# A change to a kernel

A Trainium2 kernel in raw Bass. Each change is traced through the code before it is run; then its result is given, and at the end why.

## The inputs

From the reference program:

~~~python
D_MODEL = 1024
BATCH = 1
SEQ = 256
DEPTH = 2
DEC_BATCH = 1
DEC_SEQ = 256
PAST_LEN = 128
N_EVEN = (DEPTH + 1) // 2
N_ODD = DEPTH // 2
ALPHA = (2.0 * DEPTH) ** 0.25
BETA = (8.0 * DEPTH) ** -0.25
LN_EPS = 1e-5
D_FF = 2816
CONV_W = 4
CONV_PAD_LEFT = 2
ML_WIDTH = D_MODEL
ML_HEADS = 4
ML_DH = ML_WIDTH // ML_HEADS
ML_QKV_BLOCK = 4
ML_NBLK = ML_WIDTH // ML_QKV_BLOCK
ML_CHUNK = 128
LRU_WIDTH = D_MODEL
LRU_BLOCKS = 16
LRU_BDIM = LRU_WIDTH // LRU_BLOCKS
LRU_C = 8.0
HG_HEADS = 8
HG_DH = 128
HG_WIDTH = HG_HEADS * HG_DH
HG_CHUNK = 16
RET_HEADS = 4
RET_DK = 256
RET_DV = 256
RET_QK_WIDTH = RET_HEADS * RET_DK
RET_WIDTH = RET_HEADS * RET_DV
RET_CHUNK = 128
ROPE_BASE = 10000.0
EVEN_SIZES = [ML_WIDTH, ML_WIDTH, LRU_WIDTH, LRU_WIDTH]
ODD_SIZES = [HG_WIDTH] * 5 + [RET_QK_WIDTH, RET_QK_WIDTH, RET_WIDTH, RET_WIDTH]
EVEN_IN = sum(EVEN_SIZES)
ODD_IN = sum(ODD_SIZES)
kernel_name = 'hybrid_bidir_mlstm_rglru_hgrn2_retnet_encoder'
~~~

The reference program's inputs, by name, type and shape:

~~~text
x_prompt: float32 [1, 256, 1024]
x_sample: float32 [1, 256, 1024]
ffn_a_w_in: float32 [2, 1024, 5632]
ffn_a_w_out: float32 [2, 2816, 1024]
ffn_b_w_in: float32 [2, 1024, 5632]
ffn_b_w_out: float32 [2, 2816, 1024]
ln_g: float32 [2, 3, 1024]
ln_b: float32 [2, 3, 1024]
ev_w_in: float32 [1, 1024, 4096]
ev_w_out: float32 [1, 2048, 1024]
ml_conv_w: float32 [1, 4, 1024]
ml_conv_b: float32 [1, 1024]
ml_wq: float32 [1, 256, 4, 4]
ml_wk: float32 [1, 256, 4, 4]
ml_wv: float32 [1, 256, 4, 4]
ml_w_ig: float32 [1, 2, 3072, 4]
ml_b_ig: float32 [1, 2, 4]
ml_w_fg: float32 [1, 2, 3072, 4]
ml_b_fg: float32 [1, 2, 4]
ml_norm_g: float32 [1, 1024]
lru_conv_w: float32 [1, 4, 1024]
lru_conv_b: float32 [1, 1024]
lru_w_a: float32 [1, 2, 16, 64, 64]
lru_b_a: float32 [1, 2, 1024]
lru_w_x: float32 [1, 2, 16, 64, 64]
lru_b_x: float32 [1, 2, 1024]
lru_lambda: float32 [1, 2, 1024]
od_w_in: float32 [1, 1024, 9216]
od_w_out: float32 [1, 2048, 1024]
hg_lb_logits: float32 [2, 1024]
hg_norm_g: float32 [1, 1024]
ret_norm_g: float32 [1, 1024]
~~~

## The kernel

This version passes the check below. Parts that the changes do not touch are left out, as marked.

~~~python
from contextlib import ExitStack
import concourse.bass as bass
import numpy as np
from concourse import mybir
F32 = mybir.dt.float32
F32R = mybir.dt.float32r
U8 = mybir.dt.uint8
ALU = mybir.AluOpType
ACT = mybir.ActivationFunctionType
P = 128
SEQS, L = 2, 256
T = SEQS * L
SB = L // P
NB = SEQS * SB
D = 1024
KD = D // P
FF = 2816
FT = FF // P
KH = FT // 2
# ... lines 20 to 22 left out
IN_SLOTS, OUT_SLOTS = 2 * FT, 2 * KD
EV_SLOTS, OD_SLOTS = 5 * KD, 10 * KD
NH = 4
HT = 2
HG = 8
LEVELS = 7
BY_ACT = (0, 1, 3, 4, 6, 7)
LOW_DVE = (4, 7)
PAD = 3
VEC = {}
for _name, _n in (("ln_g", 6 * KD), ("ln_b", 6 * KD), ("ml_cw", 4 * KD), ("ml_cb", KD), ("ml_g", KD),
                  ("lru_cw", 4 * KD), ("lru_cb", KD), ("b_a", 2 * KD), ("b_x", 2 * KD), ("lam", 2 * KD),
                  ("lb", 2 * KD), ("hg_g", KD), ("ret_g", KD)):
    VEC[_name] = sum(n for _, n in VEC.values()), _n
NV = sum(n for _, n in VEC.values())
CON = {}
for _name, _n in (("ident", P), ("mean_d", P), ("mean_256", P), ("mean_128", P), ("ones", P),
                  ("tri", 2 * L), ("bd", 32)):
    CON[_name] = sum(n for _, n in CON.values()), _n
NC = sum(n for _, n in CON.values())
NO = 2 * L + NH * 3 * P
def build(nc, a):
    off = [(nc.sbuf_base + 63) // 64 * 64]
    def at(name, shape, dt, where):
        return nc.alloc_sbuf_tensor_at(name, shape, dt, offset=where)
# ... lines 48 to 52 left out
    def sb(name, shape, dt=F32, area=off):
        t = at("sb_" + name, shape, dt, area[0])
        area[0] += size(shape, dt)
        assert area[0] <= nc.sbuf_usable_end, (name, area[0], nc.sbuf_usable_end)
        return t
    w4 = sb("w4", [P, 3, KD, 4])
    wg = sb("wg", [P, 3 * KD, 4, NH])
    off[0] = (off[0] + 511) // 512 * 512
    x = sb("x", [P, KD, T])
    xh = sb("xh", [P, KD, T], F32R)
    xl = sb("xl", [P, KD, T], F32R)
# ... lines 64 to 69 stand in the diff
    gb = sb("gb", [NH, 4])
    sel = sb("sel", [NH, NH, P])
    sp = sb("sp", [P, 3, 2 * KD])
# ... lines 73 to 78 stand in the diff
    negM = sb("negM", [NH, 2, T], F32, ev_area)
    thr = sb("thr", [NH, 2, T], F32, ev_area)
    free = (max(odd_area[0], ev_area[0]) + 511) // 512 * 512
    fa = [free]
    hh = sb("hh", [P, FT, T], F32R, fa)
    hl = sb("hl", [P, FT, T], F32R, fa)
    sg = sb("sg", [P, 2, T], F32, fa)
    hf = sb("hf", [P, 2, T], F32, fa)
    lt = at("sb_lt", [P, 4, T], F32, fa[0] - 4 * T * 4)
    mask_f = at("sb_mask_f", [P, LEVELS, P], F32, fa[0] - LEVELS * P * 4)
    ma = [free]
    yhA = sb("yhA", [P, KD, T], F32R, ma)
    ylA = sb("ylA", [P, KD, T], F32R, ma)
    yB = ma[0]
    yhB = sb("yhB", [P, KD, T], F32R, ma)
    ylB = sb("ylB", [P, KD, T], F32R, ma)
    q_all = at("sb_q_all", [P, KD, T], F32, free)
    k_all = at("sb_k_all", [P, KD, T], F32, free + KD * T * 4)
# ... lines 97 to 103 left out
    bd = sb("bd", [P, 3, P], F32, e0)
    assert e0[0] <= ev_area[0]
    e1 = [va[0]]
    gf = at("sb_gf", [NH, 2, T], F32, ev_area[0] - 2 * T * 4)
# ... lines 108 to 127 left out
    gst = at("sb_gst", [P, KD, T], F32, yB + KD * T * 4)
    vst = at("sb_vst", [P, KD, NB, P], F32, yB)
# ... lines 130 to 134 left out
    KQ = sb("KQ", [P, 2, 2, T], F32, ha)
# ... lines 136 to 143 left out
    rv, hrs, hsq = hi_, ks, ho
# ... lines 145 to 154 left out
    def cn(name):
        o, n = CON[name]
        return con[:, o:o + n]
    def vc(name, i, n=1):
        return vec[:, bass.ds(VEC[name][0] + i, n)]
    ident, tri = cn("ident"), cn("tri")
# ... lines 161 to 170 left out
    with ExitStack() as ctx:
        ps = ctx.enter_context(nc.psum_tensor("ps", [P, 8, T], F32))
        def sem(name):
            return ctx.enter_context(nc.semaphore("s_" + name))
        const_in, odd_in, out_done = sem("const_in"), sem("odd_in"), sem("out_done")
        x_in = [sem(f"x_in{k}") for k in range(KD)]
        raw_in, bd_in = [sem("raw_in0"), sem("raw_in1")], sem("bd_in")
        hi_done, lo_done, w_used = sem("hi_done"), sem("lo_done"), sem("w_used")
# ... lines 179 to 184 stand in the diff
        scaled = sem("scaled")
        silu_done, glu_done, h_done = sem("silu_done"), sem("glu_done"), sem("h_done")
        um_zero, u_ev, c_lin, c_done, bd_done = sem("um_zero"), sem("u_ev"), sem("c_lin"), sem("c_done"), sem("bd_done")
        q_mm, k_mm, v_mm, q_ev, k_ev, v_ev = (sem(n) for n in ("q_mm", "k_mm", "v_mm", "q_ev", "k_ev", "v_ev"))
        vt_mm, vt_ev, gates_mm, gtok_ev, rows_mm = (sem(n) for n in ("vt_mm", "vt_ev", "gates_mm", "gtok_ev", "rows_mm"))
        rows_a, g_done, marg_done, thr_done, gT_mm, gT_ev = (
            sem(n) for n in ("rows_a", "g_done", "marg_done", "thr_done", "gT_mm", "gT_ev"))
        mb_mm, part_in, qk_mm, t_done, e_done, s_done = (
            sem(n) for n in ("mb_mm", "part_in", "qk_mm", "t_done", "e_done", "s_done"))
        den_mm, abs_done, dmax_done, att_done, z_done = (
            sem(n) for n in ("den_mm", "abs_done", "dmax_done", "att_done", "z_done"))
        pv_mm, hv_done, hmean_mm, hcen_done, hsq_done = (
            sem(n) for n in ("pv_mm", "hv_done", "hmean_mm", "hcen_done", "hsq_done"))
        hvar_mm, hvar_in, hrstd_done = sem("hvar_mm"), sem("hvar_in"), sem("hrstd_done")
        mix_done = sem("mix_done")
        lzero, lu_ev, lx_done, lg_mm, gelu_done, lt_done = (
            sem(n) for n in ("lzero", "lu_ev", "lx_done", "lg_mm", "gelu_done", "lt_done"))
        la_done, lw_done, lsq_done, lix_done = (
            sem(n) for n in ("la_done", "lw_done", "lsq_done", "lix_done"))
        a_sig, a_i, a_q, a_kq, a_g, a_vt_mm, a_vt = (
            sem(n) for n in ("a_sig", "a_i", "a_q", "a_kq", "a_g", "a_vt_mm", "a_vt"))
        a_diag_mm, a_diag, a_cp, a_lv_mm, a_up, a_pred = (
            sem(n) for n in ("a_diag_mm", "a_diag", "a_cp", "a_lv_mm", "a_up", "a_pred"))
        a_off_mm, a_off, a_pv, a_sq, a_var, a_vin, a_rstd = (
            sem(n) for n in ("a_off_mm", "a_off", "a_pv", "a_sq", "a_var", "a_vin", "a_rstd"))
        r_q, r_k, rv_ev, rg_ev, rvt_mm, rvt_ev, rqk_mm, ratt_done, rz_ev, rz_done = (
            sem(n) for n in ("r_q", "r_k", "rv_ev", "rg_ev", "rvt_mm", "rvt_ev", "rqk_mm", "ratt_done", "rz_ev",
                             "rz_done"))
        kinds = ["ffn", "even", "ffn", "ffn", "odd", "ffn"]
        own = {"ffn": IN_SLOTS, "even": EV_SLOTS, "odd": OD_SLOTS}
        outs = {"ffn": OUT_SLOTS, "even": KD, "odd": KD}
        stages = []
        for kind in kinds:
            n0 = sum(own[k] + outs[k] for k, _, _ in stages)
            stages.append((kind, n0, sum(k == "ffn" for k, _, _ in stages)))
        MIX_EVEN, MIX_ODD = NH + KD, HG + NH
        EV_U, EV_M, EV_G = (lambda t: 3 * t), (lambda t: 3 * t + 1), (lambda t: 3 * t + 2)
        EV_Z = {(0, 0): 24, (0, 1): 25, (1, 0): 30, (1, 1): 31, (2, 0): 34, (2, 1): 35, (3, 0): 36, (3, 1): 37}
        ROW_BANKS = (3, 4, 5, 7)
        LRU_BANKS, QKV_BANKS = (5, 3, 4, 7), (1, 0, 5)
        EV_F = (26, 27, 28, 29, 32, 33, 38, 39)
        OD_R = 5 + 7 * HG - 1
# ... lines 227 to 232 left out
        class Slot:
            def __init__(self, n0, i, per, j):
                self.half, self.par = n0 // 2 + (per // 2) * i + j // 2, j % 2
                self.n = 2 * self.half + self.par
        block = ctx.enter_context(nc.Block())
        @block.sync
        def _(sync):
            def load(src, kt, sl):
                sync.wait_ge(hi_done, sl.n + 1)
                sync.wait_ge(lo_done, sl.n + 1)
                sync.dma_start(raw[:, sl.par, 0:kt * P], src).then_inc(raw_in[sl.par], 16)
            def stream(w, first, n, kt, n0, begun=False):
                if begun:
                    load(slot_of(w, first + 1), kt, Slot(n0, 0, 2, 1))
                with sync.Fori(int(begun), n // 2) as i:
                    for j in range(2):
                        load(slot_of(w, first + 2 * i + j), kt, Slot(n0, i, 2, j))
            def slot_of(w, n):
                return w[bass.ds(n, 1), :, :].rearrange("a p c -> (a p) c")
            load(slot_of(a["w_in"], 0), KD, Slot(0, 0, 2, 0))
            for k in range(KD):
                sync.dma_start(x[:, k, :], a["x_in"][k, :, :]).then_inc(x_in[k], 16)
            for kind, n0, fi in stages:
                if kind == "ffn":
                    stream(a["w_in"], fi * IN_SLOTS, IN_SLOTS, KD, n0, begun=n0 == 0)
                    stream(a["w_out"], fi * OUT_SLOTS, OUT_SLOTS, KH, n0 + IN_SLOTS)
                elif kind == "even":
                    for t in range(KD):
                        for j in (EV_U(t), EV_M(t), EV_G(t)):
                            load(slot_of(a["w_ev"], j), KD, Slot(n0, 0, 2, j))
# ... lines 263 to 271 left out
                    stream(a["w_evo"], 0, KD, KD, n0 + EV_SLOTS)
                else:
                    sync.wait_ge(mix_done, MIX_EVEN)
                    sync.dma_start(odc[:], a["odc"]).then_inc(odd_in, 16)
                    stream(a["w_od"], 0, OD_SLOTS, KD, n0)
                    stream(a["w_odo"], 0, KD, KD, n0 + OD_SLOTS)
# ... lines 278 to 280 left out
                    sync.wait_ge(x_act, len(BY_ACT) * (len(stages) - 1) + by_act)
                else:
                    sync.wait_ge(x_dve, (KD - len(BY_ACT)) * (len(stages) - 1) + k + 1 - by_act)
                sync.dma_start(a["out"][k, :, :], x[:, k, :]).then_inc(out_done, 16)
            sync.wait_ge(out_done, 16 * KD)
        @block.gpsimd
        def _(pool):
            pool.sem_inc(lo_done, 2)
            for t, name in ((con, "con"), (vec, "vec"), (mask_f, "pmask"), (w4, "w4"), (wg, "wg"), (gb, "gb"), (sel, "sel")):
                pool.dma_start(t[:], a[name]).then_inc(const_in, 16)
            def lo(kt, sl):
                pool.wait_ge(hi_done, sl.n + 3)
                n = kt * P
                pool.tensor_tensor(wl[:, sl.par, 0:n], raw[:, sl.par, 0:n], wh[:, sl.par, 0:n].bitcast(F32),
                                   ALU.subtract).then_inc(lo_done, 1)
            def los(n, kt, n0, last, begun=False):
                if begun:
                    lo(kt, Slot(n0, 0, 2, 2))
                with pool.Fori(int(begun), n // 2 - 1) as i:
                    for j in range(1, 3):
                        lo(kt, Slot(n0, i, 2, j))
                lo(kt, Slot(n0, n // 2 - 1, 2, 1))
                if last:
                    lo(last, Slot(n0, n // 2 - 1, 2, 2))
            def low_of_x(n):
                for k in range(KD):
                    if k not in LOW_DVE:
                        pool.wait_ge(xh_done, KD * n + k + 1)
                        pool.tensor_tensor(xl[:, k, :], x[:, k, :], xh[:, k, :].bitcast(F32),
                                           ALU.subtract).then_inc(xl_pool, 1)
            lo(KD, Slot(0, 0, 2, 0))
            low_of_x(0)
            lo(KD, Slot(0, 0, 2, 1))
            for st, (kind, n0, fi) in enumerate(stages):
                more = st < len(stages) - 1
                if kind == "ffn":
                    los(IN_SLOTS, KD, n0, KH, begun=True)
                    los(OUT_SLOTS, KH, n0 + IN_SLOTS, KD if more else 0)
                elif kind == "even":
                    los(EV_SLOTS, KD, n0, KD, begun=True)
                    los(KD, KD, n0 + EV_SLOTS, KD if more else 0)
                else:
                    los(OD_SLOTS, KD, n0, KD, begun=True)
                    los(KD, KD, n0 + OD_SLOTS, KD if more else 0)
                if more:
                    lo(KD, Slot(stages[st + 1][1], 0, 2, 1))
                    low_of_x(st + 1)
        @block.tensor
        def _(pe):
            pe.sem_inc(w_used, 2)
            def proj(bank, kt, sl, rh, rl, start=True, stop=True, ks=None):
                first, end = ks or (0, kt)
# ... lines 333 to 336 left out
                for k in range(first, end):
# ... lines 338 to 340 left out
                    mm = pe.matmul(out, w_h, rl(k), start=False, stop=stop and k == kt - 1)
                if end == kt:
                    mm.then_inc(w_used, 1)
            def of_x(bank, sl, fresh=None, ks=None):
                def x_h(k):
                    if fresh is not None:
                        pe.wait_ge(xh_done, KD * fresh + k + 1)
                    return xh[:, k, :]
# ... lines 349 to 354 left out
            def ffn_in(fi, n0, st):
                with pe.Fori(0, FT // 2) as i:
                    for b in range(2):
                        pe.wait_ge(glu_done, FT * fi + 2 * i + b + 1)
                        of_x(2 * b, Slot(n0, i, 4, 2 * b), st if b == 0 else None)
                        of_x(2 * b + 1, Slot(n0, i, 4, 2 * b + 1))
            def out_phase(ln, n0, kt, parts, second_half=None):
                per = len(parts)
                def tiles(i, first=False):
                    for b in range(2):
                        pe.wait_ge(y_done, KD * ln + 2 * i + b + 1)
                        for kh, (rh, rl) in enumerate(parts):
                            if first and b == 0 and kh == 1:
                                pe.wait_ge(*second_half)
                            if first and per == 1:
                                proj(4 + b, kt, Slot(n0, i, 2, b), rh(b == 0), rl, ks=(0, KD - HT))
                            else:
                                proj(4 + b, kt, Slot(n0, i, 2 * per, per * b + kh), rh(False), rl,
                                     start=kh == 0, stop=kh == per - 1)
                    if first and per == 1:
                        rh, rl = parts[0]
# ... lines 376 to 385 stand in the diff
                pe.matmul(ps[:, 6, :], cn("mean_d"), lt[:, 0, :], start=True, stop=False)
                pe.wait_ge(sq_done, (KD - 1) * ln + KD - 2)
                pe.matmul(ps[:, 7, :], cn("mean_d"), lt[:, 1, :], start=True, stop=False)
                pe.wait_ge(y_done, KD * (ln + 1) + 2)
                pe.matmul(ps[:, 6, :], cn("mean_d"), x[:, KD - 1, :], start=False, stop=True).then_inc(mean_mm, 1)
                pe.wait_ge(sq_done, (KD - 1) * (ln + 1))
                pe.matmul(ps[:, 7, :], cn("mean_d"), lt[:, 2, :], start=False, stop=True).then_inc(var_mm, 1)
            def head_mean(c, bank, src, banked):
                pe.wait_ge(hv_done, c + 1)
                banked()
                for z in range(HT):
                    mm = pe.matmul(ps[:, bank, :], cn("mean_256"), src[:, z, :], start=z == 0, stop=z == HT - 1)
                mm.then_inc(hmean_mm, 1)
            def head_var(c, bank, src):
                pe.wait_ge(hsq_done, c + 1)
                for z in range(HT):
                    mm = pe.matmul(ps[:, bank, :], cn("mean_256"), src(z), start=z == 0, stop=z == HT - 1)
                mm.then_inc(hvar_mm, 1)
            def even(n0, st):
                def sl(j):
                    return Slot(n0, 0, 2, j)
                def gates_and_vt(m):
# ... lines 408 to 410 left out
                    for part, src in enumerate((q_all[:, m, :], k_all[:, m, :], vf[:])):
                        for b in range(NB):
                            first, last = m == 0 and part == 0 and b == 0, m == KD - 1 and part == 2
                            mm = pe.matmul(ps[:, 6, b * 4 * NH:(b + 1) * 4 * NH], src[:, b * P:(b + 1) * P],
                                           wg[:, part * KD + m, :, :].rearrange("p y h -> p (y h)"),
                                           start=first, stop=last, skip_group_check=True)
                    if m == KD - 1:
                        mm.then_inc(gates_mm, 1)
                    pe.wait_ge(lt_done, 4 * m + 4)
                    for b in range(NB):
                        mm = pe.transpose(ps[:, 7, b * P:(b + 1) * P], vf[:, b * P:(b + 1) * P], ident)
                    mm.then_inc(vt_mm, 1)
                for t in range(KD):
                    if t >= 1:
                        pe.wait_ge(q_ev, t)
                    of_x(1, sl(EV_U(t)), st if t == 0 else None)
# ... lines 427 to 447 left out
                    pe.matmul(ps[:, bq, :], bd[:, 0, :], cc[:], start=True, stop=True).then_inc(q_mm, 1)
                    pe.wait_ge(u_ev, t + 1)
                    pe.matmul(ps[:, bk, :], bd[:, 1, :], cc[:], start=True, stop=True).then_inc(k_mm, 1)
                    pe.wait_ge(lt_done, 4 * t + 1)
                    pe.matmul(ps[:, bv, :], bd[:, 2, :], um[:, :, 2:2 + L], start=True, stop=True).then_inc(v_mm, 1)
                gates_and_vt(KD - 1)
                pe.wait_ge(gtok_ev, 1)
                for y in range(4):
                    if y == 3:
                        pe.wait_ge(vt_ev, KD)
                    for b in range(NB):
                        mm = pe.transpose(ps[0:NH, ROW_BANKS[y], b * P:(b + 1) * P], gtok[:, b, y, :], ident)
                    mm.then_inc(rows_mm, 1)
# ... lines 461 to 463 left out
                for d in range(2):
                    for b in range(NB):
                        o = (d * NB + b) * NH
                        mm = pe.transpose(ps[:, 4, o:o + NH], gi[:, d, b * P:(b + 1) * P], ident[0:NH, 0:NH])
                mm.then_inc(gT_mm, 1)
                def keys_queries(h):
                    for q in range(SEQS):
                        for sb_ in range(SB):
                            for z in range(HT):
                                o = q * L + sb_ * P
                                mm = pe.matmul(ps[:, 6 + q, sb_ * L:(sb_ + 1) * L], k_all[:, HT * h + z, o:o + P],
                                               q_all[:, HT * h + z, q * L:(q + 1) * L],
                                               start=z == 0, stop=z == HT - 1)
                    mm.then_inc(qk_mm, 1)
# ... lines 478 to 485 left out
                for h in range(NH):
# ... lines 487 to 491 left out
                    for d in range(2):
                        pe.matmul(ps[:, 2 + d, :], sel[:, h, :], negM[:, d, :], start=True, stop=True).then_inc(mb_mm, 1)
# ... lines 494 to 512 left out
                    for d, E in enumerate((Ef, Eb)):
                        pe.wait_ge(s_done, 2 * h + d + 1)
                        for q in range(SEQS):
                            pe.matmul(ps[:, 2 + d, q * L:(q + 1) * L], cn("ones"), E[:, q, 0:L], start=True, stop=False)
                            o = q * L + (P if d == 0 else 0)
                            mm = pe.matmul(ps[:, 2 + d, o:o + P], cn("ones"), E[:, q, L:L + P], start=False, stop=True)
                        mm.then_inc(den_mm, 1)
# ... lines 520 to 541 left out
                    for z in range(HT):
                        for q in range(SEQS):
                            for sb_ in range(SB):
                                o = (HT * h + z) * P
                                mm = pe.matmul(ps[:, 2 + z, q * L:(q + 1) * L], vT[:, q * SB + sb_, o:o + P],
                                               att[:, q, sb_, :], start=sb_ == 0, stop=sb_ == SB - 1)
                    mm.then_inc(pv_mm, 1)
# ... lines 549 to 557 left out
            def odd(n0, st):
                def sl(j):
                    return Slot(n0, 0, 2, j)
                for m in range(5):
                    of_x(m, sl(m), st if m == 0 else None)
                def turn_i(h):
                    pe.wait_ge(a_i, h + 1)
                    for b_ in range(NB):
                        mm = pe.transpose(ps[:, 3, b_ * P:(b_ + 1) * P], hi_[:, b_ * P:(b_ + 1) * P], ident)
                    mm.then_inc(a_vt_mm, 1)
                def variance(h):
                    pe.wait_ge(a_sq, h + 1)
                    pe.matmul(ps[:, 3 if h < HG - 1 else 6, :], cn("mean_128"), hsq[:], start=True,
                              stop=True).then_inc(a_var, 1)
                def mix(h):
                    last = h == HG - 1
                    def nxt(k, *ks):
                        of_x(k, sl(od_next(h, k)), ks=ks or None)
                    def value(*ks):
                        of_x(4, sl(od_slot(h, 1)), ks=ks)
                    def gate(*ks):
                        of_x(3, sl(od_slot(h, 3)), ks=ks)
                    def turn_v():
                        pe.wait_ge(rv_ev, h + 1)
                        for b_ in range(NB):
                            mm = pe.transpose(ps[:, 4, b_ * P:(b_ + 1) * P], rv[:, b_ * P:(b_ + 1) * P], ident)
                        mm.then_inc(rvt_mm, 1)
                    pe.wait_ge(a_q, h + 1)
                    nxt(0)
# ... lines 587 to 591 left out
                    for b_ in range(NB):
                        c = slice(b_ * P, (b_ + 1) * P)
                        mm = pe.matmul(ps[:, 5, c], ks[:, c], hq[:, c], start=True, stop=True)
                    mm.then_inc(a_diag_mm, 1)
                    for l in range(LEVELS):
                        pe.wait_ge(a_cp, LEVELS * h + l + 1)
                        if l == 0:
                            pe.wait_ge(a_pred, LEVELS * h)
                        elif l == 1:
                            pe.wait_ge(a_diag, h + 1)
                        else:
                            pe.wait_ge(a_pred, LEVELS * h + l - 1)
                        for b_ in range(NB):
                            c = slice(b_ * P, (b_ + 1) * P)
                            mm = pe.matmul(ps[:, 6 - l % 2, c], KQ[:, l % 2, 0, c], KQ[:, l % 2, 1, c],
                                           start=True, stop=True)
                        mm.then_inc(a_lv_mm, 1)
# ... lines 609 to 611 left out
                        elif l == 1:
                            value(6 if last else 7, KD)
                            pe.wait_ge(a_sig, 4 * h + 2)
                            nxt(1, 0, 4 if last else 6)
# ... lines 616 to 644 left out
                    pe.wait_ge(a_up, LEVELS * h + LEVELS)
                    pe.wait_ge(a_pred, LEVELS * h + LEVELS - 1)
                    for q in range(SEQS):
                        c0, c1 = slice(q * L, q * L + P), slice(q * L + P, q * L + L)
                        pe.matmul(ps[:, 5, c0], Lo[:, 0, c0], Up[:, 1, c1], start=True, stop=True)
                        mm = pe.matmul(ps[:, 5, c1], Up[:, 0, c1], Lo[:, 1, c0], start=True, stop=True)
                    mm.then_inc(a_off_mm, 1)
# ... lines 652 to 654 left out
                    pe.wait_ge(a_pred, LEVELS * h + LEVELS)
                    pe.wait_ge(mix_done, MIX_EVEN + h)
                    for q in range(SEQS):
                        for tb in range(SB):
                            for sb_ in range(SB):
                                o = q * L + tb * P
                                mm = pe.matmul(ps[:, 7, o:o + P], hvt[:, q * SB + sb_, :],
                                               hat[:, int(sb_ != tb), q * SB + sb_, :], start=sb_ == 0, stop=sb_ == SB - 1)
                    mm.then_inc(a_pv, 1)
# ... lines 664 to 669 left out
                def scores(r, bank):
                    for q in range(SEQS):
                        for sb_ in range(SB):
                            for z in range(HT):
                                o = q * L + sb_ * P
                                mm = pe.matmul(ps[:, bank + q, sb_ * L:(sb_ + 1) * L], rk[:, r % 2, z, o:o + P],
                                               rq[:, r % 2, z, q * L:(q + 1) * L], start=z == 0, stop=z == HT - 1)
                    mm.then_inc(rqk_mm, 1)
                def values(r, bank):
                    pe.wait_ge(ratt_done, r + 1)
                    for z in range(HT):
                        for q in range(SEQS):
                            for sb_ in range(SB):
                                mm = pe.matmul(ps[:, bank + z, q * L:(q + 1) * L], vst[:, HT * r + z, q * SB + sb_, :],
                                               ratt[:, q, sb_, :], start=sb_ == 0, stop=sb_ == SB - 1)
                    mm.then_inc(pv_mm, 1)
# ... lines 686 to 691 left out
                pe.wait_ge(rvt_ev, HG)
                scores(0, 4)
                of_x(1, sl(od_ret(0, 1)))
                pe.wait_ge(mix_done, MIX_EVEN + HG)
# ... lines 696 to 703 left out
                for r in range(1, NH):
                    c, more = NH + r, r < NH - 1
# ... lines 706 to 709 left out
                    if more:
# ... lines 711 to 715 left out
                    if more:
# ... lines 717 to 719 left out
                    if more:
# ... lines 721 to 725 left out
                    if more:
# ... lines 727 to 729 left out
                        early_out(r, 1)
            mixed = 0
            for st, (kind, n0, fi) in enumerate(stages):
                if kind == "ffn":
# ... lines 734 to 739 stand in the diff
                        (lambda fresh: lambda k: hh[:, KH + k, :], lambda k: hl[:, KH + k, :])],
                        (h_done, FT * (fi + 1)))
                else:
                    (even if kind == "even" else odd)(n0, st)
# ... lines 744 to 755 left out
                    out_phase(st, n0 + own[kind], KD, [(y, lambda k: y_l[:, k, :])])
        @block.scalar
        def _(act):
            def split(kt, sl):
                act.wait_ge(raw_in[sl.par], 16 * (sl.half + 1))
                act.wait_ge(w_used, sl.n + 1)
                act.activation(wh[:, sl.par, 0:kt * P], raw[:, sl.par, 0:kt * P], ACT.Copy).then_inc(hi_done, 1)
            def ln_and_exp():
# ... lines 764 to 770 stand in the diff
                    split(after, Slot(n0, i, 4, 2 * b + 2))
                    used(Slot(n0, i, 4, 2 * b))
                    act.wait_ge(glu_done, FT * fi + 2 * i + b + 1)
                    act.activation(sg[:, b, :], ps[:, 2 * b, :], ACT.Silu).then_inc(silu_done, 1)
                tile(0, 0, KD, begun=True)
                tile(0, 1, KD)
                with act.Fori(1, FT // 2 - 1) as i:
                    tile(i, 0, KD)
# ... lines 779 to 787 stand in the diff
                if nxt:
                    split(KD, Slot(n0, n // 2 - 1, 2, 2))
            def layer_norm(ln):
                ln_and_exp()
                if ln < len(stages) - 1:
                    split(KD, Slot(stages[ln + 1][1], 0, 2, 1))
                act.wait_ge(mean_mm, 2 * ln + 2)
                act.activation(lt[:, 0, :], ps[:, 6, :], ACT.Square).then_inc(msq_done, 1)
                act.wait_ge(var_in, ln + 1)
                act.activation(lt[:, 1, :], lt[:, 3, :], ACT.Ln).then_inc(rstd_done, 1)
                act.wait_ge(rstd_done, 2 * ln + 1)
                act.activation(ps[:, 7, :], lt[:, 1, :], ACT.Exp, scale=-0.5).then_inc(rstd_done, 1)
                for k in range(KD):
                    if k in BY_ACT:
                        act.wait_ge(scaled, KD * ln + k + 1)
                        act.activation(x[:, k, :], x[:, k, :], ACT.Identity,
                                       bias=vc("ln_b", ln * KD + k)).then_inc(x_act, 1)
                    if ln < len(stages) - 1:
                        if k in BY_ACT:
                            act.wait_ge(x_act, len(BY_ACT) * ln + sum(m <= k for m in BY_ACT))
                        else:
                            act.wait_ge(x_dve, (KD - len(BY_ACT)) * ln + sum(m not in BY_ACT for m in range(k + 1)))
                        act.activation(xh[:, k, :], x[:, k, :], ACT.Copy).then_inc(xh_done, 1)
# ... lines 811 to 819 left out
            def even(n0):
                def sl(j):
                    return Slot(n0, 0, 2, j)
                def v_turned(m):
                    act.wait_ge(vt_mm, m + 1)
                    act.activation(vT[:, :, m * P:(m + 1) * P], blocks(ps[:, 7, :]), ACT.Copy).then_inc(vt_ev, 1)
# ... lines 826 to 842 left out
                for t in range(KD):
# ... lines 844 to 848 left out
                    act.activation(lum[:, :, 2:2 + L], seqs(ps[:, 1, :]), ACT.Copy).then_inc(lu_ev, 1)
# ... lines 850 to 861 left out
                    act.activation(um[:, :, 2:2 + L], seqs(ps[:, 0, :]), ACT.Copy).then_inc(u_ev, 1)
# ... lines 863 to 875 left out
                    act.activation(q_all[:, t, :], ps[:, QKV_BANKS[0], :], ACT.Copy).then_inc(q_ev, 1)
                    act.wait_ge(k_mm, t + 1)
                    act.activation(k_all[:, t, :], ps[:, QKV_BANKS[1], :], ACT.Copy, scale=1.0 / 16.0).then_inc(k_ev, 1)
# ... lines 879 to 881 left out
                    act.activation(vf[:], ps[:, QKV_BANKS[2], :], ACT.Copy).then_inc(v_ev, 1)
# ... lines 883 to 885 left out
                act.activation(gtok[:].rearrange("p b y h -> p (b y h)"), ps[:, 6, 0:NB * 4 * NH],
                               ACT.Copy).then_inc(gtok_ev, 1)
# ... lines 888 to 891 left out
                for d in range(2):
                    act.wait_ge(rows_mm, 2 * d + 2)
                    act.activation(gi[:, d, :], ps[0:NH, ROW_BANKS[2 * d], :], ACT.Identity,
                                   bias=gb[:, 2 * d:2 * d + 1]).then_inc(rows_a, 1)
                    act.activation(gf[:, d, :], ps[0:NH, ROW_BANKS[2 * d + 1], :], ACT.Identity,
                                   bias=gb[:, 2 * d + 1:2 * d + 2]).then_inc(rows_a, 1)
# ... lines 898 to 906 left out
                act.activation(gT[:].rearrange("p d b h -> p (d b h)"), ps[:, 4, 0:2 * NB * NH],
                               ACT.Copy).then_inc(gT_ev, 1)
# ... lines 909 to 918 left out
                for h in range(NH):
# ... lines 920 to 940 left out
                    act.activation(hv[:], ps[:, 2:4, :], ACT.Copy).then_inc(hv_done, 1)
# ... lines 942 to 947 left out
            def odd(n0):
# ... lines 949 to 954 left out
                def value(h):
# ... lines 956 to 958 left out
                    act.activation(hi_[:], ps[:, 3, :], ACT.Copy).then_inc(a_i, 1)
# ... lines 960 to 976 left out
                def mix(h):
# ... lines 978 to 980 left out
                    act.activation(hvt[:], blocks(ps[:, 3, :]), ACT.Copy).then_inc(a_vt, 1)
                    for l in range(LEVELS):
                        if l == 0:
                            act.wait_ge(a_kq, h + 1)
                        else:
                            act.wait_ge(a_up, LEVELS * h + l)
                        if l >= 2:
                            act.wait_ge(a_lv_mm, LEVELS * h + l - 1)
                        KQ_l = KQ[:, l % 2, :, :]
                        act.activation(halves(KQ_l, 1 << l)[0], halves(Lo[:], 1 << l)[0], ACT.Copy)
                        act.activation(halves(KQ_l, 1 << l)[1], halves(Up[:], 1 << l)[1], ACT.Copy).then_inc(a_cp, 1)
                        if l == 0:
                            ahead(od_slot(h, 0))
                        elif l == 2:
                            ahead(od_slot(h, 1))
                            act.activation(rv[:], ps[:, 4, :], ACT.Copy).then_inc(rv_ev, 1)
# ... lines 997 to 1000 left out
                        elif l == 4:
                            ahead(od_slot(h, 3))
                            act.activation(gst[:, h, :], ps[:, 3, :], ACT.Copy).then_inc(rg_ev, 1)
                            act.wait_ge(rvt_mm, h + 1)
                            act.activation(vst[:, h, :, :], blocks(ps[:, 4, :]), ACT.Copy).then_inc(rvt_ev, 1)
# ... lines 1006 to 1014 left out
                    if h < HG - 1:
                        act.preload_act_table(ACT.Sigmoid)
                    act.wait_ge(a_off_mm, h + 1)
                    act.activation(hat[:, 1, :, :], blocks(ps[:, 5, :]), ACT.Copy).then_inc(a_off, 1)
                    if h < HG - 1:
# ... lines 1020 to 1025 left out
                    act.activation(hsq[:], ps[:, 7, :], ACT.Square).then_inc(a_sq, 1)
                front(0)
                value(0)
                for h in range(HG):
                    mix(h)
                root(HG - 1)
                def ret(r):
                    c, more = NH + r, r < NH - 1
                    act.wait_ge(mix_done, MIX_EVEN + HG + r)
# ... lines 1035 to 1039 left out
                    act.activation(rhv[:], ps[:, 6:8, :] if r == 0 else ps[:, 4:6, :], ACT.Copy).then_inc(hv_done, 1)
                    if more:
                        ahead(od_ret(r, 2 if r == 0 else 1))
                    head_square(c, rhv, rq[:, r % 2, :, :])
                    if more:
                        ahead(od_ret(r, 3 if r == 0 else 2))
                    head_rstd(c, rrec[:])
                    if more:
# ... lines 1048 to 1052 left out
                    ret(r)
            act.sem_inc(hi_done, 2)
            split(KD, Slot(0, 0, 2, 0))
            for k in range(KD):
                act.wait_ge(x_in[k], 16)
# ... lines 1058 to 1063 stand in the diff
            act.activation(sp[:, 1, :], sp[:, 1, :], ACT.Exp, scale=-1.0).then_inc(prep_a, 1)
            act.wait_ge(prep_a, 2)
            act.activation(sp[:, 1, :], sp[:, 1, :], ACT.Ln, bias=1.0).then_inc(prep_a, 1)
            act.wait_ge(prep_d, 1)
            act.activation(lb[:, 0:2, :], lb[:, 0:2, :], ACT.Exp).then_inc(prep_a, 1)
# ... lines 1069 to 1081 stand in the diff
            steps = [0]
            def step(ins, n=None):
                steps[0] += 1
                ins.then_inc(step_done, 1)
                dve.wait_ge(step_done, steps[0] + loop[0])
            loop = [0]
            class passes:
                def __init__(self, var, n, per):
                    self.var, self.n, self.per = var, n, per
                def __enter__(self):
                    loop[0], self.at = self.per * self.var, steps[0]
                def __exit__(self, *_):
                    assert steps[0] - self.at == self.per, (steps[0] - self.at, self.per)
                    steps[0] += self.per * (self.n - 1)
                    loop[0] = 0
            def ffn(fi, n0):
                n_ = FT // 2
                with dve.Fori(0, n_) as i, passes(i, n_, 2):
                    for b in range(2):
                        j = 2 * i + b
                        dve.wait_ge(silu_done, FT * fi + j + 1)
                        dve.wait_ge(w_used, Slot(n0, i, 4, 2 * b + 1).n + 3)
                        dve.scalar_tensor_tensor(hf[:, b, :], sg[:, b, :], 0.5, ps[:, 2 * b + 1, :], ALU.mult,
                                                 ALU.mult).then_inc(glu_done, 1)
                        dve.wait_ge(glu_done, FT * fi + j + 3)
                        hh_j = hh[:, bass.ds(j, 1), :].rearrange("p a t -> p (a t)")
                        step(dve.tensor_copy(hh_j, hf[:, b, :]))
                        dve.tensor_tensor(hl[:, bass.ds(j, 1), :].rearrange("p a t -> p (a t)"), hf[:, b, :],
                                          hh_j.bitcast(F32), ALU.subtract).then_inc(h_done, 1)
            def residual(ln, n0, per):
                S, Q, sq = (lt[:, k, :] for k in range(3))
                c = ps[:, 6, :]
                def done(i, k):
                    return Slot(n0, i, 2 * per, per * (k + 1) - 1).n + 3
                for k in range(2):
                    dve.wait_ge(w_used, done(0, k))
                    if per == 2:
                        ins = dve.scalar_tensor_tensor(x[:, k, :], x[:, k, :], ALPHA, ps[:, 4 + k, :], ALU.mult, ALU.add)
                    else:
# ... lines 1121 to 1126 stand in the diff
                dve.tensor_tensor(sq, x[:, 0, :], x[:, 0, :], ALU.mult)
                step(dve.tensor_tensor(Q, x[:, 1, :], x[:, 1, :], ALU.mult))
                dve.tensor_tensor(Q, Q, sq, ALU.add).then_inc(sq_done, 1)
                def from_c(x_k):
                    if per == 2:
                        return dve.scalar_tensor_tensor(x_k, x_k, ALPHA, c, ALU.mult, ALU.subtract)
                    return dve.tensor_tensor(x_k, x_k, c, ALU.subtract)
                def add(x_k, b, used):
                    dve.wait_ge(w_used, used)
                    dve.tensor_tensor(x_k, x_k, ps[:, 4 + b, :], ALU.add).then_inc(y_done, 1)
                def sums(x_k, k):
                    dve.wait_ge(y_done, KD * ln + k + 3)
                    dve.wait_ge(sum_done, (KD - 2) * ln + k - 1)
                    dve.tensor_tensor(S, S, x_k, ALU.add).then_inc(sum_done, 1)
                    dve.wait_ge(sq_done, (KD - 1) * ln + k - 1)
# ... lines 1142 to 1144 left out
                with dve.Fori(0, n_) as i, passes(i, n_, 4):
# ... lines 1146 to 1157 left out
                dve.wait_ge(y_done, KD * (ln + 1) + 2)
                dve.wait_ge(sq_done, (KD - 1) * ln + KD - 2)
                dve.tensor_tensor(sq, x[:, last, :], x[:, last, :], ALU.mult).then_inc(sq_done, 1)
            def layer_norm(ln):
                def sub(k):
                    dve.tensor_tensor(x[:, k, :], x[:, k, :], ps[:, 6, :], ALU.subtract).then_inc(sub_done, 1)
                def shift(k):
                    dve.wait_ge(scaled, KD * ln + k + 1)
                    dve.tensor_scalar(x[:, k, :], x[:, k, :], vc("ln_b", ln * KD + k), None,
                                      ALU.add).then_inc(x_dve, 1)
                dve.wait_ge(msq_done, ln + 1)
                sub(0)
                dve.wait_ge(var_mm, ln + 1)
# ... lines 1171 to 1174 left out
                dve.wait_ge(rstd_done, 2 * ln + 2)
                for k in range(KD):
                    dve.wait_ge(sub_done, KD * ln + k + 1)
# ... lines 1178 to 1189 left out
                dve.wait_ge(scaled, KD * (ln + 1))
            def low_of_x(n, k):
                dve.wait_ge(xh_done, KD * n + k + 1)
                dve.tensor_tensor(xl[:, k, :], x[:, k, :], xh[:, k, :].bitcast(F32), ALU.subtract).then_inc(xl_dve, 1)
# ... lines 1194 to 1222 left out
            def even(n0):
# ... lines 1224 to 1282 left out
                ones = cn("ones")[0:NH, 0:1].to_broadcast([NH, L])
# ... lines 1284 to 1291 left out
                def early_out(f, bank):
                    dve.wait_ge(w_used, Slot(n0, 0, 2, EV_F[f]).n + 3)
# ... lines 1294 to 1345 left out
            def odd(n0):
# ... lines 1347 to 1363 left out
                def variance(h):
                    dve.wait_ge(a_var, h + 1)
                    dve.tensor_scalar(hrs[:], ps[:, 3 if h < HG - 1 else 6, :], EPS, None, ALU.add).then_inc(a_vin, 1)
# ... lines 1367 to 1373 left out
                def mix(h):
                    def pred(l):
                        dve.wait_ge(a_lv_mm, LEVELS * h + l + 1)
                        dve.copy_predicated(hat[:, 0, :, :], pmask[:, l, None, :].to_broadcast([P, NB, P]),
                                            blocks(ps[:, 6 - l % 2, :])).then_inc(a_pred, 1)
                        dve.wait_ge(a_pred, LEVELS * h + l + 1)
                    for l in range(LEVELS):
                        B, cur, nxt_ = 1 << l, (TA, TB)[l % 2], (TB, TA)[l % 2]
                        n = T // B
                        dve.wait_ge(a_cp, LEVELS * h + l + 1)
# ... lines 1384 to 1390 left out
                        if l == 0:
# ... lines 1392 to 1394 left out
                            dve.tensor_tensor(hat[:, 0, :, :], blocks(ps[:, 5, :]),
                                              ident[:, None, :].to_broadcast([P, NB, P]), ALU.mult).then_inc(a_diag, 1)
# ... lines 1397 to 1409 left out
                def rope(r, bank, dst, done, j):
                    dve.wait_ge(w_used, Slot(n0, 0, 2, j).n + 3)
# ... lines 1412 to 1419 left out
                def early_out(r, z):
                    dve.wait_ge(w_used, Slot(n0, 0, 2, od_ret(r, 4 + z) if r < NH - 1 else od_ret(r, z)).n + 3)
# ... lines 1422 to 1425 left out
                dve.wait_ge(a_off_mm, HG)
                rope(0, 0, rq, r_q, od_next(HG - 1, 1))
                variance(HG - 1)
                rope(0, 2, rk, r_k, od_next(HG - 1, 3))
                out_of(HG - 1)
                def ret(r):
                    c, more = NH + r, r < NH - 1
                    dve.wait_ge(rqk_mm, r + 1)
                    for st in range(SB):
                        o = 2 * L + 3 * P * r + P * (1 - st)
                        at = 4 if r == 0 else 6
                        ins = dve.tensor_tensor(ratt[:, :, st, :], ps[:, at:at + 2, st * L:(st + 1) * L],
# ... lines 1438 to 1441 left out
                    if more:
# ... lines 1443 to 1448 left out
                    if more:
                        rope(r + 1, 2, rk, r_k, od_ret(r, 3))
                        early_out(r, 0)
                    early_out(r, 1)
                for r in range(NH):
                    ret(r)
            dve.sem_inc(glu_done, 2)
            for k in LOW_DVE:
                low_of_x(0, k)
            dve.sem_inc(y_done, 2)
            dve.wait_ge(const_in, 16 * 7)
            l0, l1 = vc("lb", 0, KD), vc("lb", KD, KD)
            step(dve.tensor_tensor(lb[:, 2, :], l0, l1, ALU.max))
            dve.tensor_copy(pmask[:], mask_f[:])
            dve.tensor_tensor(lb[:, 0, :], l0, lb[:, 2, :], ALU.subtract)
            dve.tensor_tensor(lb[:, 1, :], l1, lb[:, 2, :], ALU.subtract).then_inc(prep_d, 1)
            dve.tensor_scalar(hbias[:], vec[:, bass.ds(VEC["b_a"][0], 4 * KD)], 0.5, None, ALU.mult)
            dve.wait_ge(prep_a, 3)
            step(dve.tensor_scalar(sp[:, 2, :], vc("lam", 0, 2 * KD), -1.0, 0.0, ALU.mult, ALU.max))
# ... lines 1468 to 1475 left out
            for st, (kind, n0, fi) in enumerate(stages):
                if kind == "ffn":
                    ffn(fi, n0)
# ... lines 1479 to 1482 left out
                residual(st, n0 + own[kind], outs[kind] // KD)
                layer_norm(st)
def _host_constants():
    s, t = np.arange(P)[:, None], np.arange(P)[None, :]
    con = np.zeros((P, NC), np.float32)
    def put(name, v):
        o, n = CON[name]
        con[:, o:o + n] = v
    put("ident", s == t)
    put("mean_d", 1.0 / D)
    put("mean_256", 1.0 / (HT * P))
    put("mean_128", 1.0 / P)
    put("ones", 1.0)
    tri = np.zeros((P, 2 * L), np.float32)
    tri[:, 0:P][s > t] = -1e30
    tri[:, L + P:][s < t] = -1e30
    put("tri", tri)
    put("bd", np.arange(P)[:, None] // 4 == np.arange(32)[None, :])
    pmask = np.zeros((P, LEVELS, P), np.float32)
    for l in range(LEVELS):
        pmask[:, l, :] = (s >> (l + 1) == t >> (l + 1)) & (s >> l != t >> l)
    sel = np.zeros((NH, NH, P), np.float32)
# ... lines 1505 to 1518 left out
def _layout(v):
# ... lines 1520 to 1527 left out
    ffn = [(v["ffn_a_w_in"][0], v["ffn_a_w_out"][0]), (v["ffn_b_w_in"][0], v["ffn_b_w_out"][0]),
# ... lines 1529 to 1545 left out
    f, at = odo[0::2], 5 + 7 * HG - 1
    od = np.concatenate([od[:at]] + [w for r in range(NH) for w in (od[at + 4 * r:at + 4 * r + 4], f[2 * r:2 * r + 2])])
    every = list(range(KD))
    con, pmask, sel, odc = _host_constants()
    vec = np.concatenate([cols(v[n]) for n in (
        "ln_g", "ln_b", "ml_conv_w", "ml_conv_b", "ml_norm_g", "lru_conv_w", "lru_conv_b", "lru_b_a", "lru_b_x",
        "lru_lambda", "hg_lb_logits", "hg_norm_g", "ret_norm_g")], 1)
    w4 = np.stack([v[n].reshape(KD, P, 4) for n in ("ml_wq", "ml_wk", "ml_wv")]).transpose(2, 0, 1, 3)
    wg = np.stack([v["ml_w_ig"][0, 0], v["ml_w_fg"][0, 0], v["ml_w_ig"][0, 1], v["ml_w_fg"][0, 1]], 1)
    gb = np.stack([v["ml_b_ig"][0, 0], v["ml_b_fg"][0, 0], v["ml_b_ig"][0, 1], v["ml_b_fg"][0, 1]], 1)
# ... lines 1556 to 1577 left out
~~~

## The check

Each version is built for the chip and then run in the instruction-level simulator with its race detector on. The run must end, and the outputs must be finite and agree with the reference within bounds. A version can fail by a data race, a semaphore race, a deadlock, NaN or inf, wrong values, a read of memory that it has not written, or a refusal by the build. The simulator fills memory that was never written with NaN and refuses most reads of bytes that still belong to an earlier tile.

## Change 1, to the kernel above

~~~diff
--- before.py
+++ after.py
@@ -64,6 +64,7 @@
     raw = sb("raw", [P, 2, KH * P])
     wh = sb("wh", [P, 2, KH * P], F32R)
     wl = sb("wl", [P, 2, KH * P], F32R)
+    con_at = off[0]
     con = sb("con", [P, NC])
     vec = sb("vec", [P, NV])
     pmask = sb("pmask", [P, LEVELS, P], U8)
@@ -73,6 +74,7 @@
     hbias = sb("hbias", [P, 4 * KD])
     lb = sb("lb", [P, 3, KD])
     gT = sb("gT", [P, 2, NB, NH])
+    mean_r = at("sb_mean_r", [P, P], F32R, con_at + 4 * CON["mean_128"][0])
     odd_area = [off[0]]
     odc = sb("odc", [P, NO], F32, odd_area)
     ev_area = [off[0]]
@@ -179,6 +181,7 @@
         prep_d, prep_a = sem("prep_d"), sem("prep_a")
         step_done = sem("step_done")
         y_done, mean_mm, sum_done, sq_done = sem("y_done"), sem("mean_mm"), sem("sum_done"), sem("sq_done")
+        centre_in, mean_r_in = sem("centre_in"), sem("mean_r_in")
         var_mm, var_in, rstd_done = sem("var_mm"), sem("var_in"), sem("rstd_done")
         msq_done, sub_done = sem("msq_done"), sem("sub_done")
         x_dve, x_act, xh_done, xl_pool, xl_dve = (sem(n) for n in ("x_dve", "x_act", "xh_done", "xl_pool", "xl_dve"))
@@ -376,10 +379,9 @@
                         for b in range(2):
                             proj(4 + b, kt, Slot(n0, i, 2, b), rh(b == 0), rl, ks=(KD - HT, KD))
                 tiles(0, first=True)
-                for k in range(2):
-                    pe.wait_ge(y_done, KD * ln + k + 3)
-                    mm = pe.matmul(ps[:, 6, :], cn("mean_256"), x[:, k, :], start=k == 0, stop=k == 1)
-                mm.then_inc(mean_mm, 1)
+                pe.wait_ge(centre_in, ln + 1)
+                pe.matmul(ps[:, 6, :], mean_r[:], xh[:, 0, :], start=True,
+                          stop=True).then_inc(mean_mm, 1)
                 with pe.Fori(1, KD // 2) as i:
                     tiles(i)
                 pe.wait_ge(sum_done, (KD - 2) * (ln + 1))
@@ -734,6 +736,7 @@
                     ffn_in(fi, n0, st)
                     if st == 0:
                         pe.wait_ge(const_in, 16 * 7)
+                        pe.wait_ge(mean_r_in, 1)
                     pe.wait_ge(h_done, FT * fi + KH)
                     out_phase(st, n0 + IN_SLOTS, KH, [
                         (lambda fresh: lambda k: hh[:, k, :], lambda k: hl[:, k, :]),
@@ -764,7 +767,7 @@
                 act.preload_act_table_set("natural_log_exp_and_others")
             def used(sl):
                 act.wait_ge(w_used, sl.n + 3)
-            def ffn(fi, n0, nxt):
+            def ffn(fi, n0, nxt, ln):
                 def tile(i, b, after, begun=False):
                     if not begun:
                         split(KD, Slot(n0, i, 4, 2 * b + 1))
@@ -779,9 +782,14 @@
                     tile(i, 1, KD)
                 tile(FT // 2 - 1, 0, KD)
                 tile(FT // 2 - 1, 1, KH)
-                out_splits(n0 + IN_SLOTS, KH, nxt)
-            def out_splits(n0, kt, nxt, n=OUT_SLOTS):
-                with act.Fori(0, n // 2 - 1) as i:
+                out_splits(n0 + IN_SLOTS, KH, nxt, ln)
+            def out_splits(n0, kt, nxt, ln, n=OUT_SLOTS):
+                for j in range(1, 5):
+                    split(kt, Slot(n0, 0, 2, j))
+                    if j == n // KD + 1:
+                        act.wait_ge(y_done, KD * ln + 3)
+                        act.activation(xh[:, 0, :], x[:, 0, :], ACT.Copy).then_inc(centre_in, 1)
+                with act.Fori(2, n // 2 - 1) as i:
                     split(kt, Slot(n0, i, 2, 1))
                     split(kt, Slot(n0, i, 2, 2))
                 split(kt, Slot(n0, n // 2 - 1, 2, 1))
@@ -1058,6 +1066,7 @@
                 act.activation(xh[:, k, :], x[:, k, :], ACT.Copy).then_inc(xh_done, 1)
             split(KD, Slot(0, 0, 2, 1))
             act.wait_ge(const_in, 16 * 7)
+            act.activation(mean_r[:], cn("mean_128"), ACT.Copy).then_inc(mean_r_in, 1)
             lam = vc("lam", 0, 2 * KD)
             act.activation(sp[:, 1, :], lam, ACT.Abs).then_inc(prep_a, 1)
             act.wait_ge(prep_a, 1)
@@ -1069,13 +1078,13 @@
             for st, (kind, n0, fi) in enumerate(stages):
                 more = st < len(stages) - 1
                 if kind == "ffn":
-                    ffn(fi, n0, more)
+                    ffn(fi, n0, more, st)
                 elif kind == "even":
                     even(n0)
-                    out_splits(n0 + EV_SLOTS, KD, more, KD)
+                    out_splits(n0 + EV_SLOTS, KD, more, st, KD)
                 else:
                     odd(n0)
-                    out_splits(n0 + OD_SLOTS, KD, more, KD)
+                    out_splits(n0 + OD_SLOTS, KD, more, st, KD)
                 layer_norm(st)
         @block.vector
         def _(dve):
@@ -1121,6 +1130,7 @@
                         ins = dve.tensor_tensor(x[:, k, :], x[:, k, :], ps[:, 4 + k, :], ALU.add)
                     ins.then_inc(y_done, 1)
                 dve.wait_ge(mean_mm, 2 * ln + 1)
+                dve.wait_ge(y_done, KD * ln + 4)
                 dve.tensor_tensor(x[:, 0, :], x[:, 0, :], c, ALU.subtract)
                 step(dve.tensor_tensor(x[:, 1, :], x[:, 1, :], c, ALU.subtract))
                 dve.tensor_tensor(S, x[:, 0, :], x[:, 1, :], ALU.add).then_inc(sum_done, 1)
~~~

### Trace

1. The hunks, in order.
 - `con_at = off[0]` is taken just before `con`.
 - `mean_r`, [P, P] F32R, is laid over the `mean_128` columns of `con`.
 - Two semaphores are new: `centre_in` and `mean_r_in`.
 - PE `out_phase`: two `mean_256` matmuls over `x[:, 0:2]` into bank 6 become one, `mean_r` by `xh[:, 0, :]`. The waits on `y_done` become one on `centre_in`.
 - PE waits `mean_r_in` ≥ 1 at stage 0.
 - ACT `out_splits` peels slots 1 to 4, adds a copy of `x[:, 0]` into `xh[:, 0]`, and starts its loop at 2. `ln` is threaded through the calls.
 - ACT preamble writes `mean_r`.
 - DVE `residual` gains a wait on `y_done`.

2. Address of `mean_r`. `CON` puts ident at 0, mean_d at 128, mean_256 at 256 and mean_128 at 384. The alias starts at con_at + 1536 and covers 512 bytes, exactly the columns of `cn("mean_128")`. `sb` allocates at `area[0]` unrounded, so `con` does start at `con_at`. No space is added.

3. Who writes `mean_r` first? Pool's DMA fills `con`; ACT waits `const_in` ≥ 16*7, all seven loads, and copies elementwise onto the same bytes. The value is 1/128, a power of two, so rounding to F32R leaves it exact. PE waits `mean_r_in` ≥ 1 before the first `out_phase`. The odd stage's fp32 `cn("mean_128")` reads come later on PE, so they too follow the copy. No printed DVE or Pool code reads those columns. Ordered.

4. Is the new matmul legal? Both operands are F32R and written by ACT through F32R tensors, as `wh` and `xh` are for `proj`. The output is 512 fp32 columns, one 2 KiB bank, with start and stop both True. The Trainium skill's PSUM page has a `first_mm` write clear the bank's bits and overwrite, so nothing old in bank 6 is accumulated.

5. Value of `y_done` at the copy. DVE begins with `sem_inc(y_done, 2)`, and each stage adds KD = 8 (two at the front, six after them). At stage ln the start is 8ln + 2. `wait_ge(y_done, KD * ln + 3)` passes on the k = 0 update only: 3 at stage 0, 11 at stage 1, 43 at stage 5. The copy therefore reads finished `x[:, 0]`. The call passes `st`, and `layer_norm(st)` uses the same index.

6. Does the copy overwrite `xh[:, 0]` while it is still read? The k = 0 update waits `w_used` ≥ `done(0, 0)`, an output slot. PE reaches that slot after every `of_x` of the stage, and matmuls complete in program order by the TensorE page of the Trainium skill. Pool's read of `xh[:, 0]` for `xl` precedes the input projections that consume `xl`. DVE's low parts touch 4 and 7. The y operands of the mixer stages are selected in left-out lines; the printed `yhA`, `yhB` live in the `free` area. No conflict follows from the printed lines.

7. The next writer of `xh[:, 0]` is ACT in `layer_norm`, after `mean_mm` ≥ 2ln + 2. That is the second increment of the stage, later on PE than the centre matmul's 2ln + 1. The matmul has finished reading.

8. Next question: can DVE change `x[:, 0]` under the ACT copy? DVE waits `mean_mm` ≥ 2ln + 1, which comes from the matmul that waited for `centre_in`, incremented by the copy. Closed by that chain.

9. The removed PE wait also stood for completion of `x[:, 1]`. DVE itself subtracts from `x[:, 1]`, and a same-engine read after write needs a semaphore. The added `dve.wait_ge(y_done, KD * ln + 4)` is exactly that value: 4 at stage 0, 12 at stage 1. PE's `tiles(1)` has its own waits, +3 for bank 4 and +4 for bank 5, so those banks are not overwritten before their reads.

10. Bank 6 previously waited for both DVE updates, now for the first plus ACT's copy. Older DVE readers of bank 6 (`sub`, `ratt`) precede update k = 0 in DVE order; older ACT readers precede the copy in ACT's strict FIFO. The second update reads bank 5. Nothing is left reading bank 6 when the centre is written.

11. Deadlock in an ffn stage: n = 16, so the copy follows j = 3. Update k = 0 needs slot 1 used. Split 3 waits `w_used` ≥ n0' + 4, which with the initial 2 means slots 0 and 1 used. DVE can then raise `y_done`. PE needs slots 2 and 3 before `centre_in`; both are split ahead of the copy, and Pool's low part needs only `hi_done` for its own slot. Split 4 needs slot 2 used, which precedes PE's centre wait.

12. Deadlock in a mixer stage: n = 8, so the copy follows j = 2. PE interleaves slots 0 and 1, k 0 to 5 of each, then 6 and 7. Slot 0 was split before this routine and slot 1 is j = 1. Split 2 waits for slot 0 used, after which update k = 0 needs nothing more from ACT. PE can finish slot 1 and meet the centre wait. ACT then takes splits 3 and 4, needing slots 1 and 2; slot 2 is in `tiles(1)`, after the centre matmul, which needs only the copy already issued. Free of a cycle.

13. Slot coverage. Peeled j = 1..4 gives offsets 1 to 4. For n = 8 the loop runs i = 2 only, giving 5 and 6, then 7, then 8 if `nxt`. For n = 16, i = 2..6 gives 5 to 14, then 15 and 16. `Slot(n0, 0, 2, j)` gives half n0//2 + j//2 and parity j % 2, as the old loop did. Each slot is split once.

14. Values. The centre is now the mean over channels 0 to 127 of rounded x, instead of over 256 channels. Every column of `mean_r` is the same, so c is one number per token across partitions. It is subtracted from all eight blocks, and layer norm is unchanged by such a shift; true mean and variance are computed afterwards from the shifted x. Rounding in `xh` alters only the choice of shift. The cancellation in the variance stays mild with a centre near the mean.

15. Semaphores: `centre_in` is raised once per stage by ACT and awaited at ln + 1 by PE; `mean_r_in` once. Neither has a second incrementer. The printed names stay below the 256 on the core, of which some are reserved.

16. Weighing: no fault was found. The riskiest access is the early overwrite of `xh[:, 0]`, closed by `act.wait_ge(y_done, KD * ln + 3)` behind the output slot's `w_used`; the left-out mixer operands leave a small doubt. The forecast is a pass.

Verdict before the run: it passes the check (chance of passing: 88 in 100).

### Result

The version read memory that it had not written, or went out of bounds.

~~~text
RuntimeError: Attempt to read data for sbuf tensor sb_con_57 (id: 14) accessed memory that's potentially conflicting with
  - sb_mean_r_66 (line 47, 
~~~

## Trying a fix

The message refuses a read through `sb_con_57`, id 14, because of `sb_mean_r_66`; 47 is the source line given for the latter, and the text is cut there. `mean_r` starts at con_at + 4 * 384 = con_at + 1536 and covers 512 bytes, exactly the `mean_128` columns. Const DMA fills them as `con`; the new ACT activation then writes them as `mean_r`. Odd-stage `variance(h)` still reads `cn("mean_128")`, hence the refusal, although value and order are sound. The new alias and its write set it off; this reader is the likely one, since the instruction is not named. Reads after the copy must use the current owner. `mean_r[:].bitcast(F32)` supplies the same values in the same dtype. No other printed late reader uses these columns.

~~~diff
--- before.py
+++ after.py
@@ -570,5 +570,5 @@
                 def variance(h):
                     pe.wait_ge(a_sq, h + 1)
-                    pe.matmul(ps[:, 3 if h < HG - 1 else 6, :], cn("mean_128"), hsq[:], start=True,
+                    pe.matmul(ps[:, 3 if h < HG - 1 else 6, :], mean_r[:].bitcast(F32), hsq[:], start=True,
                               stop=True).then_inc(a_var, 1)
                 def mix(h):
~~~

After ACT's copy, both printed PE uses name `mean_r`, the tensor that owns the bytes, and `mean_r_in` is awaited at stage 0, long before the odd stage. The fp32 value 1/128 is unchanged, and no count or space moves. Risks are a left-out reader of `mean_128`, a refusal of the overlapping ACT copy itself, or a later fault hidden by this one. A pass is favoured. Chance of passing: 80 in 100.

The patched version passed the check.

The pass confirms that the read in `variance` was the refused one, and that ACT's own copy out of `con` is accepted; the patched version was not run on a chip. The patch renames one operand: bytes, address, dtype, value and order stay as they were, so it quiets the check by naming the recorded owner and changes nothing that the program computes. It gives up no overlap and no part of the change.

## Why change 1 failed

The deciding rule comes from the check and its message: most reads of bytes last written under one tensor are refused when made through an overlapping one. By the code, a chip would likely be unharmed: 1/128 is a power of two, so the copy leaves the value as it was, and PE waits on `mean_r_in` long before the odd stage. Before the change the read was safe because `con` alone held those bytes.

The trace in hindsight. Step 3 failed. It saw the very read, "The odd stage's fp32 `cn("mean_128")` reads come later on PE, so they too follow the copy", and ended with "Ordered." It tested order and value only, and assumed that equal bytes may be read under either name. It knew that the copy was the last write on those bytes, but did not ask under which name that write had been made. Step 2 had already computed the exact overlap, and the matmul in `variance` is printed, so the failure could be worked out beforehand from the stated check.

Step 16 then put the risk on `xh[:, 0]` and the left-out mixer operands, and wrote "no fault was found"; the alias was missing from its weighing. The `y_done`, deadlock and `Slot` counts of steps 5, 11, 12 and 13 hold on recount. The patched version leaves all of them as they were.

To carry over. When a change lays a new tensor over part of a live one and writes it, list every later read under the old name as well as under the new. Correct order and identical values do not satisfy a checker that tracks which tensor owns the bytes.
